# A change to a kernel

A Trainium2 kernel in raw Bass for eight cores. Each change is traced through the code before it is run; then its result is given, and at the end why.

## The inputs

From the reference program:

~~~python
D_MODEL = 1024
BATCH = 1
SEQ = 1024
DEPTH = 1
N_HEADS = 16
HEAD_DIM = 64
MIX_WIDTH = N_HEADS * HEAD_DIM
N_MIXERS = 2
SB_Q_BLOCK = 128
MOBA_BLOCK = 256
MOBA_TOPK = 3
MOBA_Q_CHUNK = 32
REL_BUCKETS = 32
REL_MAX_DIST = 128
LN_EPS = 1e-5
DEEPNORM_ALPHA = (2.0 * DEPTH) ** 0.25
DEEPNORM_BETA = (8.0 * DEPTH) ** -0.25
NEG_INF = -1e30
kernel_name = "hybrid_stickbreak_moba_deepnorm"
_drawn_inputs = setup_inputs
def setup_inputs(seed: int = 0) -> dict:
    key = jax.random.key(seed)
    kx, kin, kout, kg, kb, kr = jax.random.split(key, 6)
    x = jax.random.normal(kx, (BATCH, SEQ, D_MODEL), jnp.float32)
    w_in = jax.random.normal(kin, (DEPTH, D_MODEL, 4 * MIX_WIDTH), jnp.float32) * D_MODEL ** -0.5
    w_out = (jax.random.normal(kout, (DEPTH, MIX_WIDTH, D_MODEL), jnp.float32)
             * MIX_WIDTH ** -0.5 * DEEPNORM_BETA)
    ln_g = 1.0 + 0.02 * jax.random.normal(kg, (DEPTH, D_MODEL), jnp.float32)
    ln_b = 0.02 * jax.random.normal(kb, (DEPTH, D_MODEL), jnp.float32)
    rel_table = 0.2 * jax.random.normal(kr, (REL_BUCKETS, N_HEADS), jnp.float32)
    return {"x": x, "w_in": w_in, "w_out": w_out, "ln_g": ln_g, "ln_b": ln_b,
            "rel_table": rel_table}
def setup_inputs(seed=0):
    import zlib
    import numpy as np
    out = dict(_drawn_inputs(seed))
    spreads = {}
    factors = {}
    for name, (base, spread) in spreads.items():
        noise = np.random.default_rng([zlib.crc32(name.encode()), seed]).standard_normal(out[name].shape)
        drawn = base * np.exp(spread * noise) if base else spread * noise
        out[name] = __import__('jax').numpy.asarray(drawn.astype(out[name].dtype))
    for name, factor in factors.items():
        out[name] = (out[name] * factor).astype(out[name].dtype)
    return out
~~~

## The kernel

This version passes the check below. Parts that the changes do not touch are left out, as marked.

~~~python
from contextlib import ExitStack
import concourse.bass as bass
from concourse import mybir
F32 = mybir.dt.float32
F32R = mybir.dt.float32r
BF16 = mybir.dt.bfloat16
ALU = mybir.AluOpType
ACT = mybir.ActivationFunctionType
CORES = 8
P = 128
SEQ = 1024
DM = 1024
HEAD = 64
PAIRS = DM // (2 * HEAD)
KT = DM // P
ROWS = SEQ // CORES
LATE = ROWS // 2
HALF = SEQ // 2
QH = HALF // P
SCALE = float(HEAD) ** -0.5
ALPHA = 2.0 ** 0.25
EPS = 1e-5
QG_, K_, V_, WO_, RES_ = range(5)
FIRST = 2
V_PAIRS = 4
GROUPS = PAIRS // V_PAIRS
V_COLS = V_PAIRS * P
W_COLS = (slice(0, 2 * DM), slice(2 * DM, 3 * DM), slice(3 * DM, 3 * DM + KT * V_COLS))
W_SIZE = W_COLS[V_].stop
UNITS = tuple(tuple(slice(a, a + DM) for a in range(whole.start, whole.stop, DM)) for whole in W_COLS)
UNIT_COUNT = (4, 2, 4)
K_HALF = DM // 2
DUOS = PAIRS // 2
PIECE_STARTS = (0, 2, 4)
PIECES = tuple(slice(a * P, b * P) for a, b in zip(PIECE_STARTS, (*PIECE_STARTS[1:], KT)))
PIECE_AFTER = {1: 1, 3: 2}
FIRST_ORDER = ((0, 0), (1, 0), (0, 1), (1, 1), (0, 2), (1, 2), (0, 3), (1, 3), (0, 4), (0, 5), (1, 4), (0, 6), (1, 5),
               (0, 7), (1, 6), (1, 7))
HALVES = (0, 1)
SAME_WEIGHTS = (0, 2, 1)
PROJ = (0, 1)
ZB = (2, 3)
GB = 4
TB = (5, 6)
OB = 7
YB = PROJ
X_BUFS = 4
WARM_UP = 36
CHUNKS = 3
K_AFTER_TILES = {2: (0, 6), 5: (1, 2), 6: (1, 6)}
TILES_AFTER_K = {(0, 2): 0, (1, 0): 4, (1, 4): 5}
FIRST_TILES = 2
RAWS = 2
EARLY_RAWS = 3
SILUS = 3
OUT_ORDER = tuple(range(PAIRS))
STORES = (slice(0, HALF), slice(HALF, 3 * DM // 4), slice(3 * DM // 4, DM))
def schedule():
    def split(n, part):
        return [("split_w", n, (part, u)) for u in range(UNIT_COUNT[part])]
    def k_split(n, u):
        return ("split_w", n, (K_, u))
    def qg_splits(d, *units):
        return [("split_w", d, (QG_, u)) for u in units]
    def turn(p, *chunks):
        return [(step, p, i) for i in chunks for step in ("turn_w", "turn_read")]
    def v_tile(g, kt):
        return [("v", g, (kt, piece)) for piece in (0, 1)]
    def tile(g, kt):
        return [*v_tile(g, kt), ("v_read", g, kt)]
    first_v = split(0, V_)
    steps = [("first", 0, 0), *first_v[:3], ("k_read", 0, 0), ("k_read", 0, 1), first_v[3], ("own", 0, 0),
             *qg_splits(0, 0, 1), *split(2, K_)]
    steps += [("v_both", 0, 0), ("v_read", 0, 0), ("v_read", 0, 1), ("qg", 0, 0), ("qg", 0, 1), *qg_splits(0, 2, 3),
              *tile(0, 2), ("qg", 0, 2), ("qg", 0, 3), ("v", 0, (3, 0)), ("turn_qg", 0, 0), ("q_read", 0, 0), ("v", 0, (3, 1)),
              ("v_read", 0, 3), *qg_splits(1, 0, 1), ("z", 0, 0), ("z", 0, 1), ("turn_qg", 1, 0), *v_tile(0, 4),
              ("k_read", 1, 0), ("v_read", 0, 4), ("z", 0, 2), ("k_read", 1, 1), ("q_read", 1, 0), *tile(0, 5),
              *turn(0, 0), ("z", 1, 0), ("z", 1, 1), *tile(0, 6), *turn(0, 1), ("z", 1, 2), ("qg", 1, 0), ("qg", 1, 1),
              *turn(0, 2), *v_tile(0, 7), *qg_splits(1, 2, 3), ("v_read", 0, 7)]
    steps += [("k", 2, (0, 0)), ("qg", 1, 2), ("qg", 1, 3), *values(0), ("gate", 0, 0), ("k", 2, (0, 1)), ("k_read", 2, 0),
              ("turn_qg", 2, 0), ("q_read", 2, 0), *turn(1, 0), ("k", 2, (1, 0)), *turn(1, 1, 2),
              ("split_w", 1, (V_, 0)), k_split(3, 0), ("k", 2, (1, 1)), ("k_read", 2, 1), *values(1), ("gate", 1, 0),
              k_split(3, 1), ("z", 2, 0)]
    steps += [("z", 2, 1), ("k", 3, (0, 0)), ("z", 2, 2), *qg_splits(2, 0, 1), ("k", 3, (0, 1)), ("k_read", 3, 0),
              *turn(2, 0), ("turn_qg", 3, 0), ("q_read", 3, 0), ("k", 3, (1, 0)), *turn(2, 1, 2), ("split_w", 1, (V_, 1)),
              ("qg", 2, 0), ("qg", 2, 1), k_split(4, 0), *qg_splits(2, 2), ("k", 3, (1, 1)), ("k_read", 3, 1),
              *qg_splits(2, 3), *values(2), ("gate", 2, 0), k_split(4, 1), ("z", 3, 0)]
    steps += [("qg", 2, 2), ("z", 3, 1), ("qg", 2, 3), ("z", 3, 2), ("split_w", 1, (V_, 2)), ("k", 4, (0, 0)),
              ("k", 4, (0, 1)), ("k_read", 4, 0), *turn(3, 0), ("turn_qg", 4, 0), ("q_read", 4, 0), ("k", 4, (1, 0)),
              *turn(3, 1, 2), ("split_w", 1, (V_, 3)), ("k", 4, (1, 1)), ("k_read", 4, 1), *values(3), ("gate", 3, 0),
              *split(5, K_), ("z", 4, 0)]
    steps += [*v_tile(1, 0), ("z", 4, 1), ("z", 4, 2), ("v_read", 1, 0), *qg_splits(3, 0, 1), *tile(1, 1), *tile(1, 2),
              *turn(4, 0, 1), *tile(1, 3), *turn(4, 2), ("turn_qg", 5, 0), ("q_read", 5, 0), ("k", 5, (0, 0)),
              ("k", 5, (0, 1)), ("k_read", 5, 0), ("k", 5, (1, 0)), ("k", 5, (1, 1)), ("k_read", 5, 1), *split(6, K_),
              ("qg", 3, 0), ("qg", 3, 1), *qg_splits(3, 2, 3), *tile(1, 4), ("z", 5, 0), ("z", 5, 1), *tile(1, 5),
              ("z", 5, 2), ("qg", 3, 2), ("qg", 3, 3), *v_tile(1, 6), ("res", 0, 0), ("split_wo", 0, 0), ("v_read", 1, 6),
              ("turn_qg", 6, 0), ("q_read", 6, 0), *v_tile(1, 7), ("split_wo", 1, 0), ("v_read", 1, 7)]
    steps += [("k", 6, (0, 0)), *values(4), ("gate", 4, 0), ("split_wo", 2, 0), ("k", 6, (0, 1)), ("k_read", 6, 0),
              *turn(5, 0), ("k", 6, (1, 0)), *turn(5, 1, 2), k_split(7, 0), ("split_wo", 3, 0), ("k", 6, (1, 1)),
              ("k_read", 6, 1), *values(5), ("gate", 5, 0), k_split(7, 1), ("z", 6, 0)]
    steps += [("z", 6, 1), ("k", 7, (0, 0)), ("z", 6, 2), ("k", 7, (0, 1)), ("k_read", 7, 0), *turn(6, 0),
              ("turn_qg", 7, 0), ("q_read", 7, 0), ("split_wo", 4, 0), ("k", 7, (1, 0)), *turn(6, 1, 2), ("z", 7, 0),
              ("k", 7, (1, 1)), ("k_read", 7, 1), ("split_wo", 5, 0)]
    steps += [("values", 6, 0), ("values", 6, 1), ("z", 7, 1), ("z", 7, 2), ("o_read", 6, 0), ("o_read", 6, 1),
              ("gate", 6, 0), ("out", 0, 0), ("out", 1, 0), ("out", 0, 1), ("out", 1, 1), ("out", 2, 0), ("out", 2, 1), *turn(7, 0, 1),
              ("out", 3, 0), ("out", 3, 1), *turn(7, 2), ("split_wo", 6, 0), ("out", 4, 0), ("out", 4, 1),
              ("split_wo", 7, 0), *values(7), ("gate", 7, 0), ("out", 5, 0), ("out", 5, 1), ("residual", 0, 0),
              ("out", 6, 0), ("out", 6, 1), ("out", 7, 0), ("out", 7, 1)]
    return steps
def values(p):
    return [("values", p, 0), ("values", p, 1), ("o_read", p, 0), ("o_read", p, 1)]
STEPS = schedule()
RING = [(K_, 0, 0), (V_, 0, 0)] + [
    {"split_wo": (WO_, n, 0), "res": (RES_, 0, 0), "split_w": (i and i[0], n, i and i[1])}[step] for step, n, i in STEPS
    if step in ("split_wo", "res") or step == "split_w" and (n or i in ((QG_, 2), (QG_, 3))) and i != (K_, 1)]
RING_AT = {item: at for at, item in enumerate(RING)}
RING_AT.update({(K_, n, 1): at for (part, n, u), at in RING_AT.items() if part == K_})
EARLY_RING = RING_AT[WO_, 2, 0]
def ring_slots():
    slots = []
    for at in range(len(RING)):
        free = range(EARLY_RAWS if at < EARLY_RING else RAWS)
        slots.append(min(free, key=lambda slot: max((n for n in range(at) if slots[n] == slot), default=-1)))
    return slots
RING_SLOT = ring_slots()
RING_BEFORE = [max((n for n in range(at) if RING_SLOT[n] == RING_SLOT[at]), default=None) for at in range(len(RING))]
RING_LOADS = [sum(RING_SLOT[n] == RING_SLOT[at] for n in range(1, at + 1)) for at in range(len(RING))]
LAST_THIRD = max(at for at in range(len(RING)) if RING_SLOT[at] == RAWS)
def stick_breaking_rows(nc, xT, xT_own, x_own, w_qg, w_k, w_v, w_out, ln_g, ln_b, identity, first_key, out):
    with ExitStack() as ctx:
        starts = {}
        def sb(name, shape, dt=F32):
            starts[name] = -(-nc.sbuf_base // 32) * 32
            return ctx.enter_context(nc.sbuf_tensor(name, shape, dt))
        def over(name, home, column, shape):
            return nc.alloc_sbuf_tensor_at(name, shape, F32, offset=starts[home] + 4 * column)
        def sem(name):
            return ctx.enter_context(nc.semaphore(name))
        ps = ctx.enter_context(nc.psum_tensor("ps", [P, 8, HALF], F32))
        x_hi = sb("x_hi", [P, KT, SEQ], F32R)
        x_lo = sb("x_lo", [P, KT, SEQ], F32R)
        own_hi = sb("own_hi", [P, KT, ROWS], F32R)
        own_lo = sb("own_lo", [P, KT, ROWS], F32R)
        w_raw = sb("w_raw", [P, RAWS, DM])
        w_hi = sb("w_hi", [P, W_SIZE], F32R)
        w_lo = sb("w_lo", [P, W_SIZE], F32R)
        k_hi = sb("k_hi", [P, HALF], F32R)
        k_lo = sb("k_lo", [P, HALF], F32R)
        k_both = sb("k_both", [P, 2, HALF], F32R)
        q_diag = sb("q_diag", [P, 2, P], F32R)
        q_own = sb("q_own", [P, 2, 2, P], F32R)
        qg = sb("qg", [P, 4 * P])
        silu = sb("silu", [P, SILUS, ROWS])
        vv = sb("vv", [P, KT, 2 * V_PAIRS, 2 * HEAD], F32R)
# ... lines 155 to 174 left out
        qg1_raw = over("qg1_raw", "wt0", 0, [P, DM])
        early_raw = {(V_, 1): v1_raw[:, :], (V_, 2): v2_raw[:, :], (V_, 3): v3_raw[:, :], (QG_, 0): qg0_raw[:, :],
                     (QG_, 1): qg1_raw[:, :]}
        ln_par = over("ln_par", "x_hi", DM, [P, 2, DM])
# ... lines 179 to 182 left out
        raw_loaded = [sem(f"raw_loaded{slot}") for slot in range(EARLY_RAWS)]
        early_loaded = {key: sem(f"early_loaded_{('qg', 'k', 'v')[key[0]]}{key[1]}") for key in early_raw}
        piece_loaded = [[sem(f"piece_loaded{p}{n}") for n in range(len(PIECES))] for p in range(FIRST)]
        consts_loaded = sem("consts_loaded")
        ln_loaded = sem("ln_loaded")
        x_hi_done = sem("x_hi_done")
        x_lo_done = sem("x_lo_done")
        w_hi_done = [sem(f"w_hi_done_{n}") for n in ("qg", "k", "v")]
        w_split = [sem(f"w_split_{n}") for n in ("qg", "k", "v")]
        piece_split = sem("piece_split")
        cleared = sem("cleared")
# ... lines 194 to 201 left out
        k_hi_done = sem("k_hi_done")
        k_split = sem("k_split")
        v_hi_done = sem("v_hi_done")
        v_split = sem("v_split")
# ... lines 206 to 213 left out
        o_done = sem("o_done")
        o_moved = sem("o_moved")
        o_summed = sem("o_summed")
        o_added = sem("o_added")
# ... lines 218 to 229 left out
        def k_parts(p, h):
            return CHUNKS * p + (1, CHUNKS)[h]
        def hi_count(part, n, u):
            if part == K_:
                return FIRST * len(PIECES) + UNIT_COUNT[K_] * (n - FIRST) + u + 1
            return UNIT_COUNT[part] * n + u + 1
        def wait_split(engine, part, n, u):
            if part == WO_:
                engine.wait_ge(wo_split, WO_ORDER.index(n) + 1)
            elif part == RES_:
                engine.wait_ge(res_split, 1)
            elif part == K_ and n < FIRST:
                engine.wait_ge(piece_split, FIRST * (len(PIECES) - 1) + n + 1)
            else:
                engine.wait_ge(w_split[part], UNIT_COUNT[part] * (n - FIRST if part == K_ else n) + u + 1)
        def wait_used(engine, at):
            part, n, u = RING[at]
            wait_split(engine, part, n, 1 if part == K_ else u)
        def unit_cols(part, u):
            if part == K_:
                start = W_COLS[K_].start + u * K_HALF
                return slice(start, start + K_HALF)
            return UNITS[part][u % len(UNITS[part])]
        def unit_raw(part, n, u):
            raw = raw_of(part, n, u)
            return raw[:, u * K_HALF:(u + 1) * K_HALF] if part == K_ else raw
        def wo_parts(e):
            if e == 7:
                return [halves(t[:, 0, :]) for t in (x_hi, x_lo)]
            cols = (*UNITS[QG_], *UNITS[V_], *UNITS[K_])[e]
            return [halves(t[:, cols]) for t in (w_hi, w_lo)]
        def raw_of(part, n, u):
            if n == 0 and (part, u) in early_raw:
                return early_raw[part, u]
            slot = RING_SLOT[RING_AT[part, n, u]]
            return w_raw[:, slot, :] if slot < RAWS else third_raw[:, :]
        def halves(ap):
            return ap.rearrange("p (h c) -> p h c", h=2)
        def raw_sem(part, n, u):
            if n == 0 and (part, u) in early_raw:
                return early_loaded[part, u]
            return raw_loaded[RING_SLOT[RING_AT[part, n, u]]]
        def wait_raw(engine, part, n, u):
            if n == 0 and (part, u) in early_raw:
                engine.wait_ge(early_loaded[part, u], 16)
            else:
                at = RING_AT[part, n, u]
                engine.wait_ge(raw_loaded[RING_SLOT[at]], 16 * RING_LOADS[at])
        def turned_qg(p):
            at = p % 2 * 2 * P
            return ps[:, GB, at:at + P], ps[:, GB, at + P:at + 2 * P]
        def v_bank(g, kt):
            return (PROJ if g or kt >= FIRST_TILES else ZB)[kt % 2]
        def turned_parts(i):
            tile, slot = ((wt0, 0), (wt1, 0), (wt1, 2))[i]
            return tile[:, :, slot, :], tile[:, :, slot + 1, :]
        def turn_bank(p, i):
            return TB[(CHUNKS * p + i) % 2]
        def value_tiles(j):
            return vv[:, j, :, 0:HEAD], vv[:, j, :, HEAD:2 * HEAD]
        def o_cols(head):
            return slice(2 * ROWS * head, 2 * ROWS * (head + 1))
        def mine(head):
            return slice(head * HEAD, (head + 1) * HEAD)
        def gated_hi(p):
            return gated_pair[:, p, 0, :]
        def gated_lo(p):
            return gated_pair[:, p, 1, :]
        def gate(engine, ops, p):
            engine.wait_ge(o_summed, 2 * p + 2)
            if p:
# ... lines 301 to 316 left out
        def _(sp):
            def load_piece(p, n):
                raw = k1_raw if p else raw_of(K_, 0, 0)
                sp.dma_start(raw[:, PIECES[n]], w_k[p, :, PIECES[n]]).then_inc(piece_loaded[p][n], 16)
            def load_w(n, part, u):
                source = (w_qg, w_k, w_v)[part]
                sp.dma_start(raw_of(part, n, u), source[n, :, u * DM:(u + 1) * DM]).then_inc(raw_sem(part, n, u), 16)
            def load_x(n):
                if n >= X_BUFS:
                    sp.wait_ge(x_lo_done, n - X_BUFS + 2)
                source = xT[n] if n < KT else xT_own
                sp.dma_start(x_raw[:, n % X_BUFS, :], source).then_inc(x_loaded[n % X_BUFS], 16)
# ... lines 329 to 333 left out
            for n in range(1, KT):
                load_x(n)
                if n in PIECE_AFTER:
                    for p in range(FIRST):
                        load_piece(p, PIECE_AFTER[n])
            for u in range(len(UNITS[V_])):
                load_w(0, V_, u)
            load_x(KT)
            for u in range(len(UNITS[QG_])):
# ... lines 343 to 345 left out
            for at in range(RAWS, len(RING)):
                part, n, u = RING[at]
                if RING_BEFORE[at] is not None:
                    wait_used(sp, RING_BEFORE[at])
                if part in (WO_, RES_):
                    sp.dma_start(raw_of(part, n, u), w_out[n] if part == WO_ else x_own).then_inc(raw_sem(part, n, u), 16)
                else:
                    load_w(n, part, u)
# ... lines 354 to 362 left out
        def _(pe):
            def project_k(w_tiles, h, k, product, bank, last_product):
                w = w_tiles[product % 2][:, k * P:(k + 1) * P]
                x = (x_hi, x_hi, x_lo)[product][:, k, h * HALF:(h + 1) * HALF]
                last = k == KT - 1 and product == last_product
                mm = nc.tensor.matmul(ps[:, bank, :], w, x, start=(k == 0 and product == 0), stop=last)
                if last:
                    mm.then_inc(k_done, 1)
                return mm
            def first_pairs():
                for p, k in FIRST_ORDER:
                    order = [(0, 0), (1, 0), (0, 1), (1, 1), (2, 0), (2, 1)] if k == 0 else (
                        [(product, h) for product in range(3) for h in HALVES])
                    for product, h in order:
                        if product == 0:
                            pe.wait_ge(x_hi_done, 1 + h if k == 0 else k + 2)
                        if product == 2:
                            pe.wait_ge(x_lo_done, 1 + h if k == 0 else k + 2)
                        if k in PIECE_STARTS and product < 2:
                            pe.wait_ge(piece_split if product else w_hi_done[K_], FIRST * PIECE_STARTS.index(k) + p + 1)
                        w = (k1_hi, k1_lo) if p else (w_hi[:, W_COLS[K_]], w_lo[:, W_COLS[K_]])
                        project_k(w, h, k, product, (TB if p else PROJ)[h], 2)
            def keys(p, h, piece):
                if h == 0:
                    wait_split(pe, K_, p, piece)
                if piece == 0:
                    if p in K_AFTER_TILES:
                        g, kt = K_AFTER_TILES[p]
                        pe.wait_ge(v_split, KT * g + kt + h + 1)
                    else:
                        pe.wait_ge(k_split, k_parts(p - 1, h))
                for k in range(piece * KT // 2, (piece + 1) * KT // 2):
                    for product in SAME_WEIGHTS:
                        mm = project_k((w_hi[:, W_COLS[K_]], w_lo[:, W_COLS[K_]]), h, k, product, PROJ[h],
                                       SAME_WEIGHTS[-1])
                if h == 1 and piece == 0:
                    mm.then_inc(k_used, 1)
            def project_v(g, kt, piece):
                if piece == 0:
                    if (g, kt - kt % 2) in TILES_AFTER_K:
                        pe.wait_ge(k_split, k_parts(TILES_AFTER_K[g, kt - kt % 2], kt % 2))
                    else:
                        pe.wait_ge(v_split, KT * g + kt - 1)
                for k in range(piece * KT // 2, (piece + 1) * KT // 2):
                    if kt == 0 and k % 2 == 0:
                        wait_split(pe, V_, g, k // 2)
                    start = W_COLS[V_].start + k * V_COLS
                    for product in range(3):
                        x = (x_hi, x_hi, x_lo)[product][:, k, kt * P:(kt + 1) * P]
                        w = (w_hi, w_lo, w_hi)[product][:, start:start + V_COLS]
                        mm = nc.tensor.matmul(ps[:, PROJ[kt % 2], :], x, w, start=(k == 0 and product == 0),
                                              stop=(k == KT - 1 and product == 2))
                if piece == 1:
                    mm.then_inc(v_done, 1)
            def project_first_v():
                for k in range(KT):
                    if k % 2 == 0:
                        wait_split(pe, V_, 0, k // 2)
                    start = W_COLS[V_].start + k * V_COLS
                    for kt in range(FIRST_TILES):
                        for product in range(3):
                            x = (x_hi, x_hi, x_lo)[product][:, k, kt * P:(kt + 1) * P]
                            w = (w_hi, w_lo, w_hi)[product][:, start:start + V_COLS]
                            last = k == KT - 1 and product == 2
                            mm = nc.tensor.matmul(ps[:, ZB[kt], :], x, w, start=(k == 0 and product == 0), stop=last)
                            if last:
                                mm.then_inc(v_done, 1)
            def project_qg(d, u):
                if u == 0:
                    if d == 0:
                        pe.wait_ge(x_lo_done, KT + 2)
                    else:
                        pe.wait_ge(qg_split, 2 * d)
                wait_split(pe, QG_, d, u)
                for n in range(2):
                    k = 2 * u + n
                    start = UNITS[QG_][u % 2].start + n * 4 * P
                    for product in range(3):
                        x = (own_hi, own_hi, own_lo)[product][:, k, :]
                        w = (w_hi, w_lo, w_hi)[product][:, start:start + 4 * P]
                        mm = nc.tensor.matmul(ps[:, GB, :], x, w, start=(k == 0 and product == 0),
                                              stop=(k == KT - 1 and product == 2))
                mm.then_inc(qg_done, 1)
            def turn_qg(p):
                if p == 0:
                    pe.wait_ge(consts_loaded, 32)
                pe.wait_ge(qg_copied, p // 2 + 1)
                if p % 2:
                    pe.wait_ge(qg_split, p)
                for i in range(2 * (p % 2), 2 * (p % 2) + 2):
                    mm = nc.tensor.transpose(ps[:, GB, i * P:(i + 1) * P], qg[:, i * P:(i + 1) * P], ident[:, :])
                mm.then_inc(qg_turned, 1)
            def scores(p, c):
                n = CHUNKS * p + c
                if c == 0:
                    pe.wait_ge(qg_split, p + 1)
                pe.wait_ge(k_split, n + 1)
                if n >= len(ZB):
                    pe.wait_ge(sigmoids_done, n - len(ZB) + 1)
# ... lines 462 to 473 left out
                mm.then_inc(z_done, 1)
            def turn(p, i):
                n = CHUNKS * p + i
                pe.wait_ge(w_ready, n + 1)
                if n >= 2:
                    pe.wait_ge(turned_split, n - 1)
                else:
                    pe.wait_ge(k_split, k_parts(1, n))
                for t in range(QH):
                    mm = nc.tensor.transpose(ps[:, turn_bank(p, i), t * P:(t + 1) * P], take[:, i, t * P:(t + 1) * P],
                                             ident[:, :])
                mm.then_inc(turned, 1)
            def values(p, head):
                pe.wait_ge(turned_split, CHUNKS * p + 2 + head)
                if head == 0:
                    pe.wait_ge(v_split, KT * (p // V_PAIRS + 1))
                    if p:
                        pe.wait_ge(o_summed, 2 * p)
                cols = o_cols(head)
                whole = ps[:, OB, cols].rearrange("p (b s q) -> p b s q", b=2, s=2)
                for n, kt in enumerate([*range(QH, KT), *range(QH)]):
                    if kt >= QH:
                        o, w = ps[:, OB, cols], wt1[:, kt - QH, 2 * head:2 * head + 2, :]
                    else:
                        o, w = whole[:, :, 0, :], wt0[:, kt, :, mine(head)]
                    mm = nc.tensor.matmul(o, vv[:, kt, p % V_PAIRS * 2 + head, :], w, start=(n == 0), stop=(n == KT - 1))
                mm.then_inc(o_done, 1)
            def output(e, h):
                if e == OUT_ORDER[0]:
                    pe.wait_ge(k_split, k_parts(PAIRS - 1, h))
                pe.wait_ge(gated_split, e + 1)
                pe.wait_ge(wo_split, WO_ORDER.index(e) + 1)
# ... lines 506 to 511 left out
                if last:
                    mm.then_inc(y_done, 1)
            def residual():
                pe.wait_ge(res_split, 1)
                for h in HALVES:
                    for part in (res_hi, res_lo):
                        nc.tensor.matmul(ps[:, YB[h], :], ident_r[:, :], part[:, h * HALF:(h + 1) * HALF], start=False,
                                         stop=False)
# ... lines 520 to 522 left out
            for step, p, i in STEPS:
                if step == "first":
                    first_pairs()
                elif step == "qg":
                    project_qg(p, i)
                elif step == "k":
# ... lines 529 to 531 left out
                elif step == "v_both":
                    project_first_v()
                elif step == "turn_qg":
                    turn_qg(p)
                elif step == "z":
                    scores(p, i)
                elif step == "turn_w":
                    turn(p, i)
                elif step == "values":
                    values(p, i)
                elif step == "out":
                    output(p, i)
                elif step == "residual":
                    residual()
        @block.scalar
        def _(act):
            def copy(dst, src):
                return nc.scalar.activation(dst, src, ACT.Copy)
            def x_high(n):
                act.wait_ge(x_loaded[n % X_BUFS], 16 * (n // X_BUFS + (1 if n % X_BUFS else 0)))
                dst = x_hi[:, n, :] if n < KT else own_hi[:, :, :].rearrange("p k q -> p (k q)")
                copy(dst, x_raw[:, n % X_BUFS, :]).then_inc(x_hi_done, 1)
            def piece_high(p, n):
                act.wait_ge(piece_loaded[p][n], 16)
                raw, hi = (k1_raw, k1_hi) if p else (raw_of(K_, 0, 0), w_hi[:, W_COLS[K_]])
                copy(hi[:, PIECES[n]], raw[:, PIECES[n]]).then_inc(w_hi_done[K_], 1)
            def w_high(n, part, u):
                wait_raw(act, part, n, u)
                if part == QG_ and (n or u > 1):
                    act.wait_ge(qg_done, UNIT_COUNT[QG_] * n + u - 1)
                elif part == K_ and n > FIRST and u == 0:
                    act.wait_ge(k_used, n - FIRST)
                elif part == K_:
                    act.wait_ge(k_done, 2 * (n if n > FIRST else 1))
                elif part == V_ and n:
                    act.wait_ge(v_done, KT * n)
                copy(w_hi[:, unit_cols(part, u)], unit_raw(part, n, u)).then_inc(w_hi_done[part], 1)
            def k_high(p, h):
                act.wait_ge(k_done, 2 * p + h + 1)
                if p:
                    act.wait_ge(z_done, CHUNKS * p if h else CHUNKS * (p - 1) + 1)
                bank = (TB if p == 1 else PROJ)[h]
                if h == 0:
                    copy(k_hi[:, :], ps[:, bank, :]).then_inc(k_hi_done, 1)
                else:
                    for head in range(2):
                        copy(k_both[mine(head), head, :], ps[mine(head), bank, :]).then_inc(k_hi_done, 1)
            def v_high(g, j):
                act.wait_ge(v_done, KT * g + j + 1)
                if j == 0:
                    if g:
                        act.wait_ge(o_done, 2 * V_PAIRS * g)
                    else:
                        act.wait_ge(k_done, 2 * FIRST)
                src = ps[:, v_bank(g, j), :].rearrange("p (n d) -> p n d", d=HEAD)
                copy(value_tiles(j)[0], src).then_inc(v_hi_done, 1)
            def copy_qg(d):
                act.wait_ge(qg_done, UNIT_COUNT[QG_] * (d + 1))
                if d:
                    act.wait_ge(qg_turned, 2 * d)
                copy(qg[:, :], ps[:, GB, :]).then_inc(qg_copied, 1)
            def q_high(p):
                if p:
# ... lines 595 to 608 left out
            def sigmoids(p, c):
                n = CHUNKS * p + c
                act.wait_ge(z_done, n + 1)
                if p:
                    act.wait_ge(turned, CHUNKS * (p - 1) + c + 1)
                z = ps[:, ZB[n % 2], :]
                nc.scalar.activation(keep[:, c, 1:], z, ACT.Sigmoid, scale=-SCALE)
                nc.scalar.activation(take[:, c, :], z, ACT.Sigmoid, scale=SCALE).then_inc(sigmoids_done, 1)
            def turned_high(p, i):
                act.wait_ge(turned, CHUNKS * p + i + 1)
                if p and i == 0:
                    act.wait_ge(o_done, 2 * p)
                src = ps[:, turn_bank(p, i), :].rearrange("p (t q) -> p t q", t=QH)
                copy(turned_parts(i)[0], src).then_inc(turned_hi_done, 1)
            def move_o(p, head):
                act.wait_ge(o_done, 2 * p + 2)
                if p:
                    act.wait_ge(o_added, p)
                other = mine(1 - head)
                src = ps[other, OB, o_cols(head)].rearrange("p (b q) -> p b q", b=2)
                copy(osum[mine(head), :, :], src).then_inc(o_moved, 1)
            def wo_high(e):
                wait_raw(act, WO_, e, 0)
                if e < 2:
                    act.wait_ge(qg_done, UNIT_COUNT[QG_] * DUOS)
                elif e < 6:
                    act.wait_ge(v_done, KT * GROUPS)
                else:
                    act.wait_ge(k_done, 2 * PAIRS)
                copy(wo_parts(e)[0], halves(raw_of(WO_, e, 0))).then_inc(wo_hi_done, 1)
            act.wait_ge(cleared, 1)
            nc.scalar.activation(silu[:, 0, 0:1], keep[:, 0, 0:1], ACT.Sigmoid)
# ... lines 641 to 651 left out
            for step, p, i in STEPS:
                if step == "split_w":
                    w_high(p, *i)
                elif step == "own":
                    x_high(KT)
                elif step == "split_wo":
                    wo_high(p)
                elif step == "res":
# ... lines 660 to 663 left out
                    nc.scalar.activation(res_hi, raw_of(RES_, 0, 0), ACT.Copy, scale=ALPHA).then_inc(res_hi_done, 1)
                elif step == "qg" and i == UNIT_COUNT[QG_] - 1:
                    copy_qg(p)
                elif step == "k_read":
                    k_high(p, i)
                elif step == "v_read":
                    v_high(p, i)
                elif step == "q_read":
                    q_high(p)
                elif step == "z":
# ... lines 674 to 681 left out
        def _(dve):
            def x_low(n):
                dve.wait_ge(x_hi_done, n + 2)
                hi, lo = (x_hi[:, n, :], x_lo[:, n, :]) if n < KT else (
                    t[:, :, :].rearrange("p k q -> p (k q)") for t in (own_hi, own_lo))
                nc.vector.tensor_tensor(lo, x_raw[:, n % X_BUFS, :], hi.bitcast(F32),
                                        ALU.subtract).then_inc(x_lo_done, 1)
            def w_low(n, part, u):
                dve.wait_ge(w_hi_done[part], hi_count(part, n, u))
                cols = unit_cols(part, u)
                nc.vector.tensor_tensor(w_lo[:, cols], unit_raw(part, n, u), w_hi[:, cols].bitcast(F32),
                                        ALU.subtract).then_inc(w_split[part], 1)
            def k_low(p, h):
                bank = (TB if p == 1 else PROJ)[h]
                if h == 0:
                    dve.wait_ge(k_hi_done, CHUNKS * p + 1)
                    nc.vector.tensor_tensor(k_lo[:, :], ps[:, bank, :], k_hi[:, :].bitcast(F32),
                                            ALU.subtract).then_inc(k_split, 1)
                else:
                    for head in range(2):
                        dve.wait_ge(k_hi_done, CHUNKS * p + head + 2)
                        hi, lo = k_both[mine(head), head, :], k_both[mine(1 - head), head, :]
                        nc.vector.tensor_tensor(lo, ps[mine(head), bank, :], hi.bitcast(F32),
                                                ALU.subtract).then_inc(k_split, 1)
            def q_low(p):
                dve.wait_ge(q_hi_done, p + 1)
                q, g = turned_qg(p)
                for head in range(2):
                    src, hi = q[mine(head), :], q_own[mine(head), head, 0, :].bitcast(F32)
                    nc.vector.tensor_tensor(q_diag[mine(head), 1, mine(head)], src[:, 0:LATE], hi[:, 0:LATE],
                                            ALU.subtract)
                    nc.vector.tensor_tensor(q_own[mine(head), head, 1, :], src, hi, ALU.subtract)
                nc.vector.tensor_tensor(silu[:, p % SILUS, :], g, silu[:, p % SILUS, :], ALU.mult).then_inc(qg_split, 1)
            def weights(p, c):
                n = CHUNKS * p + c
                dve.wait_ge(sigmoids_done, n + 1)
                if n == 0:
                    dve.wait_ge(consts_loaded, 32)
                if c:
                    dve.wait_ge(carried, 2 * (p + 1))
                kept, at = keep[:, c, 0:HALF], first[:, 1 + HALF:]
                if c == 0:
                    kept, at = keep[:, 0, :], first[:, 0:1 + HALF]
                nc.vector.tensor_tensor_scan(kept, kept, at, 1.0 if c else 0.0, ALU.mult, ALU.max).then_inc(scanned, 1)
                dve.wait_ge(scanned, n + 1)
                if c == 0:
                    for head in range(2):
                        nc.vector.tensor_copy(keep[0:LATE, 1 + head, 0:1],
                                              keep[mine(head), 0, HALF:]).then_inc(carried, 1)
                nc.vector.tensor_tensor(take[:, c, :], take[:, c, :], keep[:, c, 0:HALF], ALU.mult).then_inc(w_ready, 1)
            def v_low(g, j):
                dve.wait_ge(v_hi_done, KT * g + j + 1)
                hi, lo = value_tiles(j)
                src = ps[:, v_bank(g, j), :].rearrange("p (n d) -> p n d", d=HEAD)
                nc.vector.tensor_tensor(lo, src, hi.bitcast(F32), ALU.subtract).then_inc(v_split, 1)
            def turned_low(p, i):
                dve.wait_ge(turned_hi_done, CHUNKS * p + i + 1)
                hi, lo = turned_parts(i)
                src = ps[:, turn_bank(p, i), :].rearrange("p (t q) -> p t q", t=QH)
                nc.vector.tensor_tensor(lo, src, hi.bitcast(F32), ALU.subtract).then_inc(turned_split, 1)
            def sum_o(p, head):
                dve.wait_ge(o_moved, 2 * p + 2)
                o = osum[mine(head), :, :]
                src = ps[mine(head), OB, o_cols(head)].rearrange("p (b q) -> p b q", b=2)
                nc.vector.tensor_tensor(o, src, o, ALU.add).then_inc(o_summed, 1)
            def wo_low(e):
                dve.wait_ge(wo_hi_done, WO_ORDER.index(e) + 1)
                hi, lo = wo_parts(e)
                nc.vector.tensor_tensor(lo, halves(raw_of(WO_, e, 0)), hi.bitcast(F32), ALU.subtract).then_inc(wo_split, 1)
            nc.vector.memset(keep[:, :, 0:1], 0.0)
            nc.vector.memset(q_diag[:, :, :].bitcast(F32), 0.0).then_inc(cleared, 1)
            nc.vector.memset(q_own[:, :, 1, :].bitcast(F32), 0.0).then_inc(cleared, 1)
            for h in HALVES:
                cols = slice(h * HALF, (h + 1) * HALF)
                dve.wait_ge(x_hi_done, h + 1)
                nc.vector.tensor_tensor(x_lo[:, 0, cols], x_raw[:, 0, cols], x_hi[:, 0, cols].bitcast(F32),
                                        ALU.subtract).then_inc(x_lo_done, 1)
            for n in range(1, KT):
                x_low(n)
            dve.wait_ge(cleared, 2)
            for step, p, i in STEPS:
                if step == "split_wo":
                    wo_low(p)
                elif step == "res":
                    dve.wait_ge(res_hi_done, 1)
                    nc.vector.scalar_tensor_tensor(res_lo, raw_of(RES_, 0, 0), ALPHA, res_hi.bitcast(F32), ALU.mult,
                                                   ALU.subtract).then_inc(res_split, 1)
                elif step == "split_w":
                    w_low(p, *i)
                elif step == "own":
                    x_low(KT)
                elif step == "k_read":
                    k_low(p, i)
                elif step == "q_read":
                    q_low(p)
                elif step == "z":
                    weights(p, i)
                elif step == "v_read":
                    v_low(p, i)
                elif step == "turn_read":
                    turned_low(p, i)
                elif step == "o_read":
                    sum_o(p, i)
                elif step == "gate" and p == PAIRS - 1:
                    gate(dve, nc.vector, p)
            steps = [0]
            def chain(op, between=None):
                steps[0] += 1
                op.then_inc(chained, 1)
                if between:
                    between()
                dve.wait_ge(chained, steps[0])
            def center(first_part, parts):
                cols = slice(first_part * DM // 4, (first_part + parts) * DM // 4)
                h, at = divmod(cols.start, HALF)
                nc.vector.scalar_tensor_tensor(y[:, cols], ps[:, YB[h], at:at + parts * DM // 4], mean,
                                               ln_par[:, 0, cols], ALU.subtract, ALU.mult)
            m = moments
            mean, var, var_eps, sd, r, c = (m[:, i:i + 1] for i in range(6))
            dve.wait_ge(ln_loaded, 32)
            for h in range(2):
                dve.wait_ge(y_done, h + 1)
                stat = nc.vector.bn_stats(stats[:, h, :], ps[:, YB[h], :])
            chain(stat)
            chain(nc.vector.bn_aggr(m[:, 0:2], stats[:, :, :]))
            nc.vector.tensor_scalar(var_eps, var, EPS, None, ALU.add).then_inc(var_ready, 1)
            center(0, 2)
            dve.wait_ge(root_done, 1)
            chain(nc.vector.reciprocal(r, sd), lambda: center(2, 1))
            chain(nc.vector.tensor_scalar(c, var_eps, r, r, ALU.mult, ALU.mult), lambda: center(3, 1))
# ... lines 812 to 817 left out
        def _(pool):
            def piece_low(p, n):
                pool.wait_ge(w_hi_done[K_], FIRST * n + p + 1)
                raw, hi, lo = (k1_raw, k1_hi, k1_lo) if p else (raw_of(K_, 0, 0), w_hi[:, W_COLS[K_]], w_lo[:, W_COLS[K_]])
                nc.gpsimd.tensor_tensor(lo[:, PIECES[n]], raw[:, PIECES[n]], hi[:, PIECES[n]].bitcast(F32),
                                        ALU.subtract).then_inc(piece_split, 1)
            for n in range(len(PIECES)):
                for p in range(FIRST):
                    piece_low(p, n)
            for step, p, i in STEPS:
                if step == "gate" and p < PAIRS - 1:
                    gate(pool, nc.gpsimd, p)
WO_ORDER = [p for step, p, _ in STEPS if step == "split_wo"]
def kernel(x, w_in, w_out, ln_g, ln_b, rel_table):
# ... lines 832 to 850 left out
    for core in range(CORES):
# ... lines 852 to 854 left out
        both = np.concatenate([place - HALF, place])[:, None] == np.arange(HALF)
# ... lines 856 to 864 left out
    args = [nc.dram_tensor(f"in_{n}", maps[0][n].shape, mybir.dt.from_np(maps[0][n].dtype), kind="ExternalInput").ap()
            for n in names]
    args.append(nc.dram_tensor("out_y", (ROWS, DM), F32, kind="ExternalOutput").ap())
# ... lines 868 to 870 left out
    for core in range(CORES):
# ... lines 872 to 874 left out
~~~

## The check

Each version is built for the chip and then run in the instruction-level simulator with its race detector on. The run must end, and the outputs must be finite and agree with the reference within bounds. A version can fail by a data race, a semaphore race, a deadlock, NaN or inf, wrong values, a read of memory that it has not written, or a refusal by the build. The simulator fills memory that was never written with NaN and refuses most reads of bytes that still belong to an earlier tile.

## Change 1, to the kernel above

~~~diff
--- before.py
+++ after.py
@@ -31,6 +31,7 @@
 UNIT_COUNT = (4, 2, 4)
 K_HALF = DM // 2
 DUOS = PAIRS // 2
+V_PIECES = 4
 PIECE_STARTS = (0, 2, 4)
 PIECES = tuple(slice(a * P, b * P) for a, b in zip(PIECE_STARTS, (*PIECE_STARTS[1:], KT)))
 PIECE_AFTER = {1: 1, 3: 2}
@@ -65,46 +66,47 @@
     def turn(p, *chunks):
         return [(step, p, i) for i in chunks for step in ("turn_w", "turn_read")]
     def v_tile(g, kt):
-        return [("v", g, (kt, piece)) for piece in (0, 1)]
+        return [("v", g, (kt, piece)) for piece in range(V_PIECES)]
     def tile(g, kt):
         return [*v_tile(g, kt), ("v_read", g, kt)]
     first_v = split(0, V_)
     steps = [("first", 0, 0), *first_v[:3], ("k_read", 0, 0), ("k_read", 0, 1), first_v[3], ("own", 0, 0),
              *qg_splits(0, 0, 1), *split(2, K_)]
     steps += [("v_both", 0, 0), ("v_read", 0, 0), ("v_read", 0, 1), ("qg", 0, 0), ("qg", 0, 1), *qg_splits(0, 2, 3),
-              *tile(0, 2), ("qg", 0, 2), ("qg", 0, 3), ("v", 0, (3, 0)), ("turn_qg", 0, 0), ("q_read", 0, 0), ("v", 0, (3, 1)),
-              ("v_read", 0, 3), *qg_splits(1, 0, 1), ("z", 0, 0), ("z", 0, 1), ("turn_qg", 1, 0), *v_tile(0, 4),
+              *tile(0, 2), ("qg", 0, 2), ("qg", 0, 3), v_tile(0, 3)[0], ("turn_qg", 0, 0), ("q_read", 0, 0), *v_tile(0, 3)[1:],
+              ("v_read", 0, 3), ("z", 0, 0), ("z", 0, 1), ("turn_qg", 1, 0), *v_tile(0, 4),
               ("k_read", 1, 0), ("v_read", 0, 4), ("z", 0, 2), ("k_read", 1, 1), ("q_read", 1, 0), *tile(0, 5),
-              *turn(0, 0), ("z", 1, 0), ("z", 1, 1), *tile(0, 6), *turn(0, 1), ("z", 1, 2), ("qg", 1, 0), ("qg", 1, 1),
+              *turn(0, 0), ("z", 1, 0), ("z", 1, 1), *qg_splits(1, 0, 1), *tile(0, 6), *turn(0, 1), ("z", 1, 2), ("qg", 1, 0), ("qg", 1, 1),
               *turn(0, 2), *v_tile(0, 7), *qg_splits(1, 2, 3), ("v_read", 0, 7)]
-    steps += [("k", 2, (0, 0)), ("qg", 1, 2), ("qg", 1, 3), *values(0), ("gate", 0, 0), ("k", 2, (0, 1)), ("k_read", 2, 0),
-              ("turn_qg", 2, 0), ("q_read", 2, 0), *turn(1, 0), ("k", 2, (1, 0)), *turn(1, 1, 2),
-              ("split_w", 1, (V_, 0)), k_split(3, 0), ("k", 2, (1, 1)), ("k_read", 2, 1), *values(1), ("gate", 1, 0),
+    steps += [("k", 2, (0, 0)), ("qg", 1, 2), ("qg", 1, 3), *values(0), ("gate", 0, 0), *qg_splits(2, 0),
+              ("k", 2, (0, 1)), ("k_read", 2, 0), *turn(1, 0), ("turn_qg", 2, 0), ("q_read", 2, 0), ("k", 2, (1, 0)),
+              *turn(1, 1, 2), *qg_splits(2, 1), k_split(3, 0), ("k", 2, (1, 1)), ("k_read", 2, 1), *values(1), ("gate", 1, 0),
               k_split(3, 1), ("z", 2, 0)]
-    steps += [("z", 2, 1), ("k", 3, (0, 0)), ("z", 2, 2), *qg_splits(2, 0, 1), ("k", 3, (0, 1)), ("k_read", 3, 0),
-              *turn(2, 0), ("turn_qg", 3, 0), ("q_read", 3, 0), ("k", 3, (1, 0)), *turn(2, 1, 2), ("split_w", 1, (V_, 1)),
+    steps += [("z", 2, 1), ("k", 3, (0, 0)), ("z", 2, 2), ("k", 3, (0, 1)), ("k_read", 3, 0),
+              *turn(2, 0), ("turn_qg", 3, 0), ("q_read", 3, 0), ("k", 3, (1, 0)), *turn(2, 1, 2), ("split_w", 1, (V_, 0)),
               ("qg", 2, 0), ("qg", 2, 1), k_split(4, 0), *qg_splits(2, 2), ("k", 3, (1, 1)), ("k_read", 3, 1),
               *qg_splits(2, 3), *values(2), ("gate", 2, 0), k_split(4, 1), ("z", 3, 0)]
-    steps += [("qg", 2, 2), ("z", 3, 1), ("qg", 2, 3), ("z", 3, 2), ("split_w", 1, (V_, 2)), ("k", 4, (0, 0)),
+    steps += [("qg", 2, 2), ("z", 3, 1), ("qg", 2, 3), ("z", 3, 2), ("split_w", 1, (V_, 1)), ("k", 4, (0, 0)),
               ("k", 4, (0, 1)), ("k_read", 4, 0), *turn(3, 0), ("turn_qg", 4, 0), ("q_read", 4, 0), ("k", 4, (1, 0)),
-              *turn(3, 1, 2), ("split_w", 1, (V_, 3)), ("k", 4, (1, 1)), ("k_read", 4, 1), *values(3), ("gate", 3, 0),
-              *split(5, K_), ("z", 4, 0)]
+              *turn(3, 1, 2), ("split_w", 1, (V_, 2)), ("k", 4, (1, 1)), ("k_read", 4, 1), *values(3), ("gate", 3, 0),
+              ("split_w", 1, (V_, 3)), *split(5, K_), ("z", 4, 0)]
     steps += [*v_tile(1, 0), ("z", 4, 1), ("z", 4, 2), ("v_read", 1, 0), *qg_splits(3, 0, 1), *tile(1, 1), *tile(1, 2),
               *turn(4, 0, 1), *tile(1, 3), *turn(4, 2), ("turn_qg", 5, 0), ("q_read", 5, 0), ("k", 5, (0, 0)),
               ("k", 5, (0, 1)), ("k_read", 5, 0), ("k", 5, (1, 0)), ("k", 5, (1, 1)), ("k_read", 5, 1), *split(6, K_),
               ("qg", 3, 0), ("qg", 3, 1), *qg_splits(3, 2, 3), *tile(1, 4), ("z", 5, 0), ("z", 5, 1), *tile(1, 5),
               ("z", 5, 2), ("qg", 3, 2), ("qg", 3, 3), *v_tile(1, 6), ("res", 0, 0), ("split_wo", 0, 0), ("v_read", 1, 6),
               ("turn_qg", 6, 0), ("q_read", 6, 0), *v_tile(1, 7), ("split_wo", 1, 0), ("v_read", 1, 7)]
-    steps += [("k", 6, (0, 0)), *values(4), ("gate", 4, 0), ("split_wo", 2, 0), ("k", 6, (0, 1)), ("k_read", 6, 0),
-              *turn(5, 0), ("k", 6, (1, 0)), *turn(5, 1, 2), k_split(7, 0), ("split_wo", 3, 0), ("k", 6, (1, 1)),
+    steps += [("k", 6, (0, 0)), ("split_wo", 2, 0), *values(4), ("gate", 4, 0), ("split_wo", 3, 0), ("k", 6, (0, 1)),
+              ("k_read", 6, 0), *turn(5, 0), ("k", 6, (1, 0)), *turn(5, 1, 2), k_split(7, 0), ("split_wo", 4, 0),
+              ("k", 6, (1, 1)),
               ("k_read", 6, 1), *values(5), ("gate", 5, 0), k_split(7, 1), ("z", 6, 0)]
     steps += [("z", 6, 1), ("k", 7, (0, 0)), ("z", 6, 2), ("k", 7, (0, 1)), ("k_read", 7, 0), *turn(6, 0),
-              ("turn_qg", 7, 0), ("q_read", 7, 0), ("split_wo", 4, 0), ("k", 7, (1, 0)), *turn(6, 1, 2), ("z", 7, 0),
-              ("k", 7, (1, 1)), ("k_read", 7, 1), ("split_wo", 5, 0)]
+              ("turn_qg", 7, 0), ("q_read", 7, 0), ("split_wo", 5, 0), ("k", 7, (1, 0)), *turn(6, 1, 2), ("z", 7, 0),
+              ("k", 7, (1, 1)), ("k_read", 7, 1), ("split_wo", 6, 0)]
     steps += [("values", 6, 0), ("values", 6, 1), ("z", 7, 1), ("z", 7, 2), ("o_read", 6, 0), ("o_read", 6, 1),
               ("gate", 6, 0), ("out", 0, 0), ("out", 1, 0), ("out", 0, 1), ("out", 1, 1), ("out", 2, 0), ("out", 2, 1), *turn(7, 0, 1),
-              ("out", 3, 0), ("out", 3, 1), *turn(7, 2), ("split_wo", 6, 0), ("out", 4, 0), ("out", 4, 1),
-              ("split_wo", 7, 0), *values(7), ("gate", 7, 0), ("out", 5, 0), ("out", 5, 1), ("residual", 0, 0),
+              ("out", 3, 0), ("out", 3, 1), *turn(7, 2), ("split_wo", 7, 0), ("out", 4, 0), ("out", 4, 1),
+              *values(7), ("gate", 7, 0), ("out", 5, 0), ("out", 5, 1), ("residual", 0, 0),
               ("out", 6, 0), ("out", 6, 1), ("out", 7, 0), ("out", 7, 1)]
     return steps
 def values(p):
@@ -115,7 +117,7 @@
     if step in ("split_wo", "res") or step == "split_w" and (n or i in ((QG_, 2), (QG_, 3))) and i != (K_, 1)]
 RING_AT = {item: at for at, item in enumerate(RING)}
 RING_AT.update({(K_, n, 1): at for (part, n, u), at in RING_AT.items() if part == K_})
-EARLY_RING = RING_AT[WO_, 2, 0]
+EARLY_RING = RING_AT[WO_, 3, 0]
 def ring_slots():
     slots = []
     for at in range(len(RING)):
@@ -403,7 +405,7 @@
                         pe.wait_ge(k_split, k_parts(TILES_AFTER_K[g, kt - kt % 2], kt % 2))
                     else:
                         pe.wait_ge(v_split, KT * g + kt - 1)
-                for k in range(piece * KT // 2, (piece + 1) * KT // 2):
+                for k in range(piece * KT // V_PIECES, (piece + 1) * KT // V_PIECES):
                     if kt == 0 and k % 2 == 0:
                         wait_split(pe, V_, g, k // 2)
                     start = W_COLS[V_].start + k * V_COLS
@@ -412,7 +414,7 @@
                         w = (w_hi, w_lo, w_hi)[product][:, start:start + V_COLS]
                         mm = nc.tensor.matmul(ps[:, PROJ[kt % 2], :], x, w, start=(k == 0 and product == 0),
                                               stop=(k == KT - 1 and product == 2))
-                if piece == 1:
+                if piece == V_PIECES - 1:
                     mm.then_inc(v_done, 1)
             def project_first_v():
                 for k in range(KT):
@@ -740,7 +742,7 @@
                 src = ps[:, turn_bank(p, i), :].rearrange("p (t q) -> p t q", t=QH)
                 nc.vector.tensor_tensor(lo, src, hi.bitcast(F32), ALU.subtract).then_inc(turned_split, 1)
             def sum_o(p, head):
-                dve.wait_ge(o_moved, 2 * p + 2)
+                dve.wait_ge(o_moved, 2 * p + head + 1)
                 o = osum[mine(head), :, :]
                 src = ps[mine(head), OB, o_cols(head)].rearrange("p (b q) -> p b q", b=2)
                 nc.vector.tensor_tensor(o, src, o, ALU.add).then_inc(o_summed, 1)
~~~

### Trace

1. The diff in order.
   - `V_PIECES = 4`: `v_tile` emits four steps per tile. In `project_v`, the `k` range and the `v_done` increment change. Banks PROJ.
   - STEPS: `qg_splits(1, 0, 1)` moves after `("z", 1, 1)`. `qg_splits(2, 0)` and `(2, 1)` move before `k_split(3, 0)`. Each group-1 `V_` split moves later. `("turn_qg", 2, 0)` goes behind `turn(1, 0)`, and `split_wo` 2 to 7 move earlier. This touches RING, the raw slots, `w_hi`, `w_lo`, bank GB and the split semaphores.
   - `EARLY_RING` becomes `RING_AT[WO_, 3, 0]`: the slot choice for one more ring item.
   - `sum_o` waits on `o_moved` at `2 * p + head + 1` instead of `2 * p + 2`: bank OB and `osum`.

2. Pieces. `range(piece * KT // V_PIECES, (piece + 1) * KT // V_PIECES)` gives k = 0,1; 2,3; 4,5; 6,7. Piece 0 holds the waits and the start flag at k = 0. Piece 3 holds k = 7, the stop flag and `mm.then_inc(v_done, 1)`. Each tile still increments once. For kt = 0, `wait_split(pe, V_, g, k // 2)` fires for units 0, 1, 2, 3, one per piece. The split tile (0, 3) has `turn_qg(0)` between its pieces 0 and 1. That writes GB (bank 4), while the tile accumulates in PROJ[1] (bank 1), so no accumulation bits are shared.

3. The ring. The new order is K0, V0(u0), K2, QG0u2, QG0u3, QG1u0..u3 (5 to 8), QG2u0, QG2u1, K3, V1u0, K4, QG2u2, QG2u3, V1u1, V1u2, V1u3, K5, QG3u0, QG3u1, K6, QG3u2, QG3u3, RES (25), WO0 (26), WO1 (27), WO2 (28), WO3 (29), K7, WO4 to WO7.
   With three slots and the least recently used one taken, item n < 28 has slot n % 3. Item 28 now chooses among three: last uses are slot 0 at 27, slot 1 at 25, slot 2 at 26, so slot 1. Under the former limit of 28 it chose among two slots and also got slot 1. Does the third slot live longer, over memory reused elsewhere? `LAST_THIRD` is 26 in both versions. The home of `third_raw` is in an omitted line, but its last tenant stays WO0.

4. Could the loads deadlock against the splits? SP walks RING in order and waits through `wait_used` on the previous tenant's split. ACT and DVE consume in STEPS order, from which RING is built. For item 9 (QG2u0, slot 0) the earlier tenant is item 6 (QG1u1), split many steps before. For item 16 (V1u1, slot 1) it is item 13 (K4), split before it. For WO4 the last tenant is two items back. Every wait points backward in the same list, and `RING_LOADS` is recomputed with it.

5. Moved QG splits: is a weight buffer overwritten while PE reads it? `w_high(1, QG_, 0)` waits `qg_done` 3 and u = 1 waits 4, after units (0, 2) and (0, 3), the former users of those halves. `w_high(2, QG_, 0)` waits 7 and u = 1 waits 8; PE has `("qg", 1, 2)` and `("qg", 1, 3)` earlier in STEPS, so the waits can be met. ACT runs `copy_qg(1)` at `("qg", 1, 3)` beforehand. The first readers, `("qg", 1, 0)` and `("qg", 2, 0)`, stand after their splits and call `wait_split`. `w_lo` follows `w_hi_done[QG_]`, whose order 4n + u + 1 is kept.

6. Moved V and WO splits. `V_` units of group 1 wait `v_done` 8, reached after tile (0, 7); all four precede `v_tile(1, 0)`. `split_wo` 2 to 5 need `v_done` 16, reached by `v_tile(1, 7)` before `("k", 6, (0, 0))`. `split_wo` 6 writes the K columns and needs `k_done` 16; it now stands after `("k_read", 7, 1)`, so PE has issued the last K product. `split_wo` 7 writes `x_hi[:, 0, :]`, again behind `k_done` 16. WO_ORDER stays 0 to 7, so `output` still waits e + 1.

7. `turn_qg(2)` behind `turn(1, 0)`. PE: `turn(1, 0)` is n = 3, waiting `w_ready` 4 and `turned_split` 2, both from earlier steps. ACT's `turned_high(1, 0)` waits `o_done` 2, from `values(0)` earlier on PE. Then `q_read` 2 comes in the same order on all engines. `scores(2, 0)` waits `qg_split` 3, later than it. The omitted lines of `q_high` and `scores` cannot be checked, but no cycle appears in the printed waits.

8. `sum_o`, data first. ACT runs `move_o(p, 0)`: `other = mine(1)`, reading partitions 64 to 127 of OB, columns 0 to 255, into `osum[0:64]`. It then runs `move_o(p, 1)`: `other = mine(0)`, reading partitions 0 to 63, columns 256 to 511, into `osum[64:128]`. DVE's `sum_o(p, 0)` reads `osum[0:64]`, written by the first move, and `o_moved` 2p + 1 covers that. `sum_o(p, 1)` waits 2p + 2. For p = 0 the thresholds are 1 and 2; for p = 3, 7 and 8; for p = 7, 15 and 16. One engine increments `o_moved` in order, so the values of `osum` are right. `o_summed` 2p + 2 still follows both moves, so PE's next `values` write to OB stays guarded.

9. The same line as to the bank. Question: what does ACT do while `sum_o(p, 0)` reads? `sum_o(p, 0)` reads `ps[mine(0), OB, 0:256]`, bank 7, partitions 0 to 63, quadrants 0 and 1. It may start when `o_moved` reaches 2p + 1, that is, when `move_o(p, 0)` completes. ACT's next instruction is `move_o(p, 1)`, reading `ps[mine(0), OB, 256:512]`: bank 7, the same partitions 0 to 63. Its waits, `o_done` 2p + 2 and `o_added` p, were already met by the first move. Nothing orders it against `sum_o(p, 0)`.
   The former wait of 2p + 2 put it behind both moves; that was the only order. The Trainium skill's PSUM page says that two engines on the same bank and quadrant at once collide, ScalarE read with VectorE read and disjoint columns included, and that the readers get wrong data. Different columns and both being reads therefore do not close this.

10. Is a like overlap present elsewhere, as a contrast? `k_low` for h = 1 starts head 0 while ACT copies head 1, but there ACT reads `ps[mine(1), ...]` and DVE `ps[mine(0), ...]`, different quadrants, which may be accessed together. `move_o` crosses halves through `mine(1 - head)`, so that argument does not carry over. `sum_o(p, 1)` reads partitions 64 to 127 after both moves, so it is clean. The first exposure is p = 0, at the first `("o_read", 0, 0)`.

11. Weighing. The ring, the splits, the piece counts and the moved transposes close, and no deadlock or stale read follows from the printed waits. The fault is the unordered pair `move_o(p, 1)` on ACT and `sum_o(p, 0)` on DVE in bank OB, partitions 0 to 63, for each p. The overlap is likely, because the semaphore that releases DVE comes just as ACT goes on to its second move. The forecast is a PSUM bank conflict at pair 0. The doubt is whether the checker reports a conflict between two reads; if it does not, the version would pass.

Verdict before the run: it fails with a data race (chance of passing: 27 in 100).

### Result

The version failed with a data race.

~~~text
PsumBankConflict: PSUM bank conflict (core 0): DVE READ(ps) and the earlier Activation READ(ps) both use PSUM bank 7, partitions 0-31, and nothing orders them: the earlier instruction is Activation instruction #78 and engine DVE is only synchronized with Activation instructions through #77.
Prior Instruction I-1909 : ACT Activation wait:S[o_done]>=2 out=[dt.float32@osum_set+16384:[[256, 64], [1, 256]]] in=[dt.float32@ps_set+3840:[[4096, 64], [1, 256]], 0, 1, 0] func=ActivationFunctionType.Copy  update:S[o_moved]++1
Current Instruction I-2434 : DVE TensorTensor wait:S[o_moved]>=1 out=[dt.float32@osum_set:[[256, 64], [1, 256]]] in=[dt.float32@ps_set+3584:[[4096, 64], [1, 256]], dt.float32@osum_set:[[256, 64], [1, 256]]] op=AluOpType.add  update:S[o_summed]++1
~~~

## Trying a fix

Steps 8 and 9 already found this fault. The message's ACT instruction #78, reading bank 7 from `ps_set+3840`, is `move_o(0, 1)`; the DVE TensorTensor on `o_moved>=1`, reading from `ps_set+3584`, is `sum_o(0, 0)`. The wait must again cover both moves: `2 * p + 2`.

~~~diff
--- before.py
+++ after.py
@@ -743,5 +743,5 @@
                 nc.vector.tensor_tensor(lo, src, hi.bitcast(F32), ALU.subtract).then_inc(turned_split, 1)
             def sum_o(p, head):
-                dve.wait_ge(o_moved, 2 * p + head + 1)
+                dve.wait_ge(o_moved, 2 * p + 2)
                 o = osum[mine(head), :, :]
                 src = ps[mine(head), OB, o_cols(head)].rearrange("p (b q) -> p b q", b=2)
~~~

With `2 * p + 2`, both reads of `sum_o` start only after both moves of that pair have completed, and the next pair's moves wait on `o_added` as before. ACT issues both moves without needing `sum_o`, so no cycle arises. The remaining risk is a second fault behind the first: the run stopped at pair 0, so the later ring slots, moved splits and left-out lines are untested. The trace found these closed in the printed code. Chance of passing: 88 in 100.

The patched version passed the check.

The run confirms that the wait on both moves clears the conflict and that no second fault stood behind it in the simulator; the patched version was not run on a chip. The patch cures the fault: the reads by `sum_o(p, 0)` and `move_o(p, 1)` need an order, and this wait gives one. It gives up one line of the change, and with it the overlap of `sum_o(p, 0)` with `move_o(p, 1)`. The new ring order, splits and pieces stay.

## Why change 1 failed

The rule is from the Trainium skill's PSUM page: two engines on one bank and 32-partition quadrant at once collide, a ScalarE read with a VectorE read and disjoint columns included. Before the change, the wait for both moves was the only order between the two reads.

By that page a run on a chip would go wrong wherever the reads overlap: error 1004 and mostly wrong data for the colliding readers. On a chip this kernel was not run.

The trace in hindsight. The forecast was right. Step 9 decided it: it asked what ACT does next and refused to let different columns or two reads close the question. Step 8 had rightly cleared the `osum` data.

The result settles the doubt in step 11: the checker reports a conflict between two reads. The patched version keeps the ring, split and piece changes, so no fault in them shows in the simulator. Step 3 rested partly on the unseen home of `third_raw`, step 7 on unseen lines of `q_high` and `scores`. "The overlap is likely" was a guess at timing.

To carry over. When a semaphore threshold on a PSUM access is lowered to the one producer step its data needs, check also which bank and quadrants the other engine's instructions touch that nothing else orders against it. The old count may have been the only thing keeping two accesses to one bank and quadrant apart, even two reads.
